# Encoder layer with seven-product matmuls, windowed attention and gated token mixing

A Trainium2 kernel in Tile, and a series of changes to it. Each change is traced through the code, then its result is given.

Large products run as sweeps of seven half-size products (`ORDER`). In each pass 48 matmuls take `wt` weights and `a` operands, both split into a high and a low part, and accumulate into one of two `ps` tiles. Most other work (weight loads, operand loads, `leave_product`, norms, attention, token mixing) is Python generators that `Line` resumes at modelled times while the program is being written. Each engine executes its instructions in the order in which they are issued this way. Data dependencies and slot releases are tracked automatically, and a tile's first write waits for a free slot of its tag; intermediate results go to DRAM scratch tiles.

## The inputs

The reference program's inputs, by name, type and shape:

~~~text
x_prompt: float32 [1, 1024, 2048]
x_sample: float32 [1, 512, 2048]
p_prompt: float32 [1, 1, 1024, 256]
p_sample: float32 [1, 1, 512, 256]
pre_norm_g: float32 [1, 2048]
w_in: float32 [1, 2048, 5632]
attn_sink: float32 [1, 8]
gmlp_ln_g: float32 [1, 1024]
gmlp_ln_b: float32 [1, 1024]
gmlp_ws: float32 [1, 8, 128, 128]
gmlp_bs: float32 [1, 8, 128]
w_out: float32 [1, 2048, 2048]
post_norm_g: float32 [1, 2048]
w_pe: float32 [1, 256, 2048]
w_pg: float32 [1, 2048, 2048]
~~~

## The kernel

This version passes the check below.

~~~python
import heapq
from contextlib import ExitStack
import concourse.bass as bass
import concourse.tile as tile
from concourse import mybir
from concourse.masks import make_identity
from concourse._compat import with_exitstack
F32 = mybir.dt.float32
F32R = mybir.dt.float32r
AF = mybir.ActivationFunctionType
ALU = mybir.AluOpType
P = 128
D = 2048
KT = D // P
T = 512
NH = 8
EPS = 1e-6
SCALE = float(P) ** -0.5
TOK = 1536
HT = TOK // 2
CH = HT // 2
NB = TOK // P
HB = HT // P
ORDER = (3, 5, 7, 1, 4, 2, 6)
A_OF = {1: (1, (0, 0), (1, 1)), 2: (1, (1, 0), (1, 1)), 3: (0, (0, 0)), 4: (0, (1, 1)),
        5: (1, (0, 0), (0, 1)), 6: (-1, (1, 0), (0, 0)), 7: (-1, (0, 1), (1, 1))}
B_OF = {1: (1, (0, 0), (1, 1)), 2: (0, (0, 0)), 3: (-1, (0, 1), (1, 1)), 4: (-1, (1, 0), (0, 0)),
        5: (0, (1, 1)), 6: (1, (0, 0), (0, 1)), 7: (1, (1, 0), (1, 1))}
class Line:
    def __init__(self):
        self.now = 0.0
        self.jobs = []
        self.count = 0
    def spawn(self, gen, after=0.0):
        self.count += 1
        heapq.heappush(self.jobs, (self.now + after, self.count, gen))
    def _step(self):
        due, c, gen = heapq.heappop(self.jobs)
        self.now = max(self.now, due)
        try:
            wait = next(gen)
            heapq.heappush(self.jobs, (max(self.now - 1.5, due) + wait, c, gen))
        except StopIteration:
            pass
    def spend(self, us):
        self.now += us
    def run_due(self):
        while self.jobs and self.jobs[0][0] <= self.now:
            self._step()
    def until(self, done):
        while not done():
            self._step()
def lazy(make):
    yield from make()
def when(done):
    while not done():
        yield 0.5
@with_exitstack
def tile_encoder_layer(ctx: ExitStack, tc: tile.TileContext, xT, pT, wall, pre_g, post_g, sink,
                       ln_g, ln_b, wsT, bs, cos, sin, mask, out):
    nc = tc.nc
    const = ctx.enter_context(tc.tile_pool(name="const", bufs=1))
    ap_ = ctx.enter_context(tc.tile_pool(name="ap", bufs=8))
    arp = ctx.enter_context(tc.tile_pool(name="arp", bufs=8))
    wtp = ctx.enter_context(tc.tile_pool(name="wtp", bufs=3))
    wrp = ctx.enter_context(tc.tile_pool(name="wrp", bufs=4))
    cp = ctx.enter_context(tc.tile_pool(name="cp", bufs=16))
    wk = ctx.enter_context(tc.tile_pool(name="wk", bufs=6))
    s4p = ctx.enter_context(tc.tile_pool(name="s4p", bufs=5))
    pp = ctx.enter_context(tc.tile_pool(name="pp", bufs=4))
    small = ctx.enter_context(tc.tile_pool(name="small", bufs=2))
    psm = ctx.enter_context(tc.tile_pool(name="psm", bufs=2, space=bass.MemoryType.PSUM))
    pss = ctx.enter_context(tc.tile_pool(name="pss", bufs=4, space=bass.MemoryType.PSUM))
    dram = ctx.enter_context(tc.tile_pool(name="dram", bufs=1, space=bass.MemoryType.DRAM))
    E = mybir.EngineType
    ctx.enter_context(tc.manual_schedule(engines={E.PE, E.DVE, E.Activation, E.Pool, E.SP}))
    line = Line()
    def work(name):
        return wk.tile([P, HT], F32, tag="wk", name=name)
    def four(name, shape=None, dt=F32):
        return s4p.tile(shape or [P, 1024], dt, tag="s4", name=name)
    def spare(name, yes):
        return arp.tile([P, HT], F32, tag="ar", name=name) if yes else work(name)
    def banks(name):
        return psm.tile([P, 2, T], F32, tag="ps", name=name)
    def side(name):
        return pss.tile([P, T], F32, tag="sd", name=name)
    def scratch(name, shape):
        return dram.tile(shape, F32, tag=name, name=name)
    def load(dst, src):
        nc.sync.dma_start(out=dst, in_=src)
    store = load
    ident = const.tile([P, P], F32, tag="ident", name="ident")
    make_identity(nc, ident)
    ones = const.tile([P, P], F32, tag="ones", name="ones")
    nc.vector.memset(ones, 1.0)
    nhalf = const.tile([P, HB], F32, tag="nhalf", name="nhalf")
    nc.vector.memset(nhalf, -0.5)
    def add(eng, o, a, b):
        eng.tensor_tensor(out=o, in0=a, in1=b, op=ALU.add)
    def sub(eng, o, a, b):
        eng.tensor_tensor(out=o, in0=a, in1=b, op=ALU.subtract)
    def mul(eng, o, a, b):
        eng.tensor_tensor(out=o, in0=a, in1=b, op=ALU.mult)
    V, G = nc.vector, nc.gpsimd
    def split_to(src, hi, lo, us=1.2):
        nc.scalar.activation(hi, src, AF.Copy)
        yield us
        sub(V, lo, src, hi.bitcast(F32))
    def halves(t):
        return t.rearrange("p (c x) -> p c x", c=2)
    def mm3(ps, l, r, start, stop, us):
        nc.tensor.matmul(ps, lhsT=l[0], rhs=r[0], start=start, stop=False)
        nc.tensor.matmul(ps, lhsT=l[0], rhs=r[1], start=False, stop=False)
        nc.tensor.matmul(ps, lhsT=l[1], rhs=r[0], start=False, stop=stop)
        line.spend(3 * us)
    def cols(c, n):
        return [("c", c + i) for i in range(n)]
    def grps(c, n, off=0):
        return [("g", c, off + i * P) for i in range(n)]
    w_k, w_v = grps(0, 2), grps(0, 2, 256)
    w_ga = cols(4, 4) + cols(12, 4)
    w_q = cols(8, 4) + cols(16, 4)
    w_u = cols(20, 4) + cols(36, 4)
    w_vg = grps(24, 4) + grps(28, 4)
    w_gg = cols(32, 4) + cols(40, 4)
    w_y = grps(44, 4) + cols(48, 12)
    w_pg = grps(62, 4) + cols(66, 12)
    C_PE = 60
    def load_w(dst, f, h):
        if f[0] == "c":
            load(dst, wall[f[1], :, h * 1024:(h + 1) * 1024])
            return
        for i in range(2):
            src = wall[f[1] + 2 * h + i].rearrange("p (k n) -> p k n", k=4)
            load(dst[:, i * 512:(i + 1) * 512].rearrange("p (k n) -> p k n", k=4),
                 src[:, :, f[2]:f[2] + P])
    class Sweep:
        def __init__(self, name, a, pairs, leave):
            self.name, self.a, self.pairs, self.leave = name, a, pairs, leave
            n = len(pairs)
            self.u, self.v = [None] * n, [None] * n
    weights, raw, operands, passes = {}, {}, {}, [0]
    def make_weights(j, sw, pr, i):
        nm = f"{sw.name}{pr}_{i}"
        sign, *quarters = B_OF[pr]
        rs = []
        for kh, n in quarters:
            r = wrp.tile([P, 1024], F32, tag="wr", name=f"wr{nm}_{n}{kh}")
            load_w(r, sw.pairs[i][n][0], kh)
            rs.append(r)
        yield 9.0
        if sign:
            (add if sign > 0 else sub)(G, rs[0], rs[0], rs[1])
            yield 3.5
        yield from when(lambda: passes[0] >= j - 2)
        w = wtp.tile([P, 2, 1024], F32R, tag="wt", name=f"wt{nm}")
        yield from split_to(rs[0], w[:, 0, :], w[:, 1, :])
        weights[j] = w
    def fetch_operand(s, sw, pr, k):
        nm = f"{sw.name}{pr}_{k}"
        sign, *quarters = A_OF[pr]
        rs = []
        for pool, tag, (th, kh) in zip((arp, wk), ("ar", "wk"), quarters):
            r = pool.tile([P, HT], F32, tag=tag, name=f"ar{nm}_{th}{kh}")
            load(r, sw.a[th][kh][k])
            rs.append(r)
        if sign:
            yield 9.0
            (add if sign > 0 else sub)(V, rs[0], rs[0], rs[1])
        raw[s, k] = rs[0]
    def split_operand(s, sw, pr, k):
        yield from when(lambda: (s, k) in raw)
        a = ap_.tile([P, 2, HT], F32R, tag="a", name=f"a{sw.name}{pr}_{k}")
        yield from split_to(raw.pop((s, k)), a[:, 0, :], a[:, 1, :], 1.0)
        operands[s, k] = a
    def leave_product(sw, pr, i, ps):
        nm = f"{sw.name}_{i}"
        p = ps[:, :, 0:CH]
        if pr == 3:
            sw.u[i] = cp.tile([P, HT], F32, tag="c", name=f"u{nm}")
            nc.scalar.activation(halves(sw.u[i]), p, AF.Copy)
            return
        if pr == 5:
            sw.v[i] = cp.tile([P, HT], F32, tag="c", name=f"v{nm}")
        u, v = halves(sw.u[i]), halves(sw.v[i])
        if pr == 7:
            sub(V, v, p, v)
            return
        if pr == 1:
            add(V, v, v, p)
            add(V, u, u, p)
            return
        n, h = {5: (1, 0), 4: (0, 0), 2: (0, 1), 6: (1, 1)}[pr]
        if pr == 5:
            nc.scalar.activation(v, p, AF.Copy)
            o = spare(f"o{nm}_{pr}", sw.name != "a" and i < 5)
            add(V, halves(o), u, p)
        elif pr == 4:
            o = spare(f"o{nm}_{pr}", i < 5)
            add(V, halves(o), v, p)
            nc.scalar.activation(v, p, AF.Copy)
        elif pr == 2:
            o = sw.v[i]
            add(V, v, v, p)
            sub(V, u, u, p)
        else:
            o = sw.u[i]
            add(V, u, u, p)
        yield 1.3
        yield from sw.leave(sw.pairs[i][n], h, o)
    def norm_job(acc, name, into):
        ps = side(f"ss_{name}")
        for t in range(HB):
            nc.tensor.matmul(ps[:, t:t + 1], lhsT=acc[:, t * P:(t + 1) * P], rhs=ones[:, 0:1],
                             start=True, stop=True)
        line.spend(0.5)
        yield 0.8
        col = small.tile([P, HB], F32, tag="rstd", name=f"rstd_{name}")
        V.tensor_scalar(out=col, in0=ps[:, 0:HB], scalar1=1.0 / D, scalar2=EPS,
                        op0=ALU.mult, op1=ALU.add)
        yield 0.4
        G.tensor_tensor(out=col, in0=col, in1=nhalf, op=ALU.pow)
        yield 2.0
        dg = work(f"dg_{name}")
        V.tensor_tensor(out=dg.rearrange("p (t q) -> p t q", t=HB),
                        in0=ident.unsqueeze(1).broadcast_to([P, HB, P]),
                        in1=col.unsqueeze(2).broadcast_to([P, HB, P]), op=ALU.mult)
        yield 2.0
        rb = four(f"rb_{name}")
        for c in range(2):
            ps = side(f"rb_{name}{c}")
            nc.tensor.matmul(ps[:, 0:CH], lhsT=ones, rhs=dg[:, c * CH:(c + 1) * CH], start=True, stop=True)
            line.spend(0.65)
            nc.scalar.activation(rb[:, c * CH:(c + 1) * CH], ps[:, 0:CH], AF.Copy)
        yield 0.8
        into.append(rb)
    def accumulate(acc, first, x, sq, eng):
        if first:
            nc.scalar.activation(acc[:, 0:HT], x, AF.Square)
            return
        nc.scalar.activation(sq, x, AF.Square)
        yield 1.2
        add(eng, acc[:, 0:HT], acc[:, 0:HT], sq)
    pre_sb = const.tile([P, KT], F32, tag="pre", name="pre_sb")
    pq, wpe, x0, x_acc, x_rb, x_sum = {}, {}, {}, [], [], [0, 0]
    def pe_operand(k, h):
        r = arp.tile([P, HT], F32, tag="ar", name=f"pr{k}_{h}")
        load(r, pT[k * P:(k + 1) * P, h * HT:(h + 1) * HT])
        yield 5.0
        a = ap_.tile([P, 2, HT], F32R, tag="a", name=f"pa{k}_{h}")
        yield from split_to(r, a[:, 0, :], a[:, 1, :], 1.0)
        pq[k, h] = a
    def pe_weights(i):
        r = wrp.tile([P, 1024], F32, tag="wr", name=f"wrpe{i}")
        load(r, wall[C_PE + i // 2, :, (i % 2) * 1024:(i % 2 + 1) * 1024])
        yield 4.5
        w = wtp.tile([P, 2, 1024], F32R, tag="wt", name=f"wtpe{i}")
        yield from split_to(r, w[:, 0, :], w[:, 1, :])
        wpe[i] = w
    def x0_tile(k):
        t = cp.tile([P, HT], F32, tag="c", name=f"x0_{k}")
        load(t, xT[k * P:(k + 1) * P, 0:HT])
        x0[k] = t
        yield 7.0 + 0.6 * k
        if k == 0:
            x_acc.append(four("accx0"))
        yield from accumulate(x_acc[0], k == 0, t, None if k == 0 else work(f"sq{k}"), G)
        x_sum[0] += 1
    def after(done, *gens):
        yield from when(done)
        for g in gens:
            line.spawn(g)
    post_sb = const.tile([P, KT], F32, tag="post", name="post_sb")
    sink_sb = const.tile([P, NH], F32, tag="sink", name="sink_sb")
    nsink = const.tile([P, NH], F32, tag="nsink", name="nsink")
    mask_sb = const.tile([P, 3 * P], F32, tag="mask", name="mask_sb")
    lng = const.tile([P, NH], F32, tag="lng", name="lng")
    lnb = const.tile([P, NH], F32, tag="lnb", name="lnb")
    tab = {}
    def load_late():
        load(post_sb, post_g)
        load(sink_sb, sink.partition_broadcast(P))
        load(mask_sb, mask)
        for t, src in ((lng, ln_g), (lnb, ln_b)):
            load(t, src.rearrange("o (h p) -> p (o h)", p=P))
        for nm, src in (("cos", cos), ("sin", sin)):
            tab[nm] = four(nm)
            load(tab[nm], src)
        yield 9.0
        V.tensor_scalar(out=nsink, in0=sink_sb, scalar1=-1.0, scalar2=None, op0=ALU.mult)
    pe_d = [[scratch(f"pe{j}_{h}", [P, HT]) for h in range(2)] for j in range(KT)]
    def leave_pe(j, h, ps):
        o = arp.tile([P, HT], F32, tag="ar", name=f"pe{j}_{h}")
        V.tensor_copy(out=halves(o), in_=ps[:, :, 0:CH])
        yield 1.6
        store(pe_d[j][h], o)
    line.spawn(pe_weights(0))
    for k in range(2):
        line.spawn(pe_operand(k, 0))
    for k in range(2):
        line.spawn(pe_operand(k, 1), 0.1)
    line.spawn(pe_weights(1), 0.2)
    line.run_due()
    line.spend(0.3)
    line.run_due()
    load(pre_sb, pre_g)
    for k in range(KT):
        line.spawn(x0_tile(k), 0.1)
    line.spawn(after(lambda: x_sum[0] == KT, lazy(lambda: norm_job(x_acc[0], "x0", x_rb))), 20.0)
    def embed():
        for j in range(16):
            line.until(lambda: j // 4 in wpe)
            if j in (1, 6):
                line.spawn(pe_weights(2 + j // 4))
            if j == 8:
                line.spawn(load_late())
            if j == 12:
                line.spawn(make_weights(1, *items[1]))
            w = wpe[j // 4]
            for h in range(2):
                line.until(lambda: (0, h) in pq and (1, h) in pq)
                ps = banks(f"pspe{j}_{h}")
                for k in range(2):
                    a = (j % 4) * 256 + k * P
                    for c in range(2):
                        mm3(ps[:, c, 0:CH], [w[:, s, a:a + P] for s in range(2)],
                            [pq[k, h][:, s, c * CH:(c + 1) * CH] for s in range(2)], k == 0, k == 1, 0.1733)
                    line.run_due()
                line.spawn(leave_pe(j, h, ps), 0.1)
    hn = [[[scratch(f"h{t}{q}_{k}", [P, HT]) for k in range(8)] for q in range(2)] for t in range(2)]
    def normed(t, k, rb):
        V.scalar_tensor_tensor(out=t, in0=t, scalar=pre_sb[:, k:k + 1], in1=rb[:, 0:HT],
                               op0=ALU.mult, op1=ALU.mult)
    def quarters(tile_of):
        return [[[tile_of(8 * q + k, t) for k in range(8)] for q in range(2)] for t in range(2)]
    a_x = quarters(lambda k, t: hn[t][k // 8][k % 8])
    embedded = []
    def first_operand(k):
        if k >= 4:
            yield from when(lambda: embedded)
        raw[0, k] = x0[k]
        yield from split_operand(0, sweeps[0], 3, k)
    def x0_normed():
        yield from when(lambda: x_rb)
        for k in range(KT):
            normed(x0[k], k, x_rb[0])
            if k < 8:
                line.spawn(first_operand(k), 1.3)
            yield 2.2
            store(hn[0][k // 8][k % 8], x0[k])
    q_d = [[scratch(f"q{g}_{h}", [4, P, HT]) for h in range(2)] for g in range(2)]
    k_d = [scratch(f"k{g}", [P, TOK]) for g in range(2)]
    v_d = [scratch(f"v{g}", [NB, P, P]) for g in range(2)]
    vg_d = [scratch(f"vg{h}", [HB, P, 1024]) for h in range(2)]
    gu_d = [[scratch(f"gu{i}_{h}", [P, HT]) for h in range(2)] for i in range(8)]
    gum_d = [[scratch(f"gum{i}_{h}", [P, HT]) for h in range(2)] for i in range(8)]
    at_d = [[scratch(f"at{g}_{h}", [4, P, HT]) for h in range(2)] for g in range(2)]
    m1 = [[scratch(f"ma{i}_{h}", [P, HT]) for h in range(2)] for i in range(8)]
    m2 = [[scratch(f"mm{i}_{h}", [P, HT]) for h in range(2)] for i in range(8)]
    y_d = [[scratch(f"y{k}_{h}", [P, HT]) for h in range(2)] for k in range(KT)]
    x2_d = [[scratch(f"x2{k}_{h}", [P, HT]) for h in range(2)] for k in range(KT)]
    y_acc, y_rb, y_sum = [None, None], [[], []], [0, 0]
    attended, mixed = set(), set()
    vg_left, qkv_left = [0, 0], [0]
    def rope(o, h, dst, name):
        b = work(f"rb{name}")
        segs = ((0, HT, 0),) if h == 0 else ((0, 256, HT), (256, HT, 0))
        for s, e, p in segs:
            c, sn = tab["cos"][:, p:p + e - s], tab["sin"][:, p:p + e - s]
            mul(V, b[0:64, s:e], o[64:128, s:e], sn[64:128])
            mul(V, b[64:128, s:e], o[0:64, s:e], sn[0:64])
            mul(G, o[:, s:e], o[:, s:e], c)
        yield 4.5
        add(G, o, o, b)
        yield 3.0
        store(dst, o)
        qkv_left[0] += 1
    def turned(o, name, dst, left, i):
        t = work(f"tn{name}")
        for c in range(2):
            ps = side(f"tn{name}{c}")
            for j in range(3):
                s = c * CH + j * P
                nc.tensor.transpose(ps[:, j * P:(j + 1) * P], o[:, s:s + P], ident)
            line.spend(0.33)
            nc.scalar.activation(t[:, c * CH:(c + 1) * CH], ps[:, 0:CH], AF.Copy)
        yield 2.5
        store(dst, t.rearrange("p (t d) -> p t d", t=HB))
        left[i] += 1
    come = {}
    def prepare(f, h, early):
        kind, i = f[1], f[2]
        nm = f"{kind}{i}_{h}"
        if kind == "ga":
            line.until(lambda: all((i // 4, n) in attended for n in range(h * HB, (h + 1) * HB)))
            t = come[kind, i, h] = spare(f"at{nm}", early)
            load(t, at_d[i // 4][h][i % 4])
        elif kind == "gg":
            line.until(lambda: all((h, c) in mixed for c in range(2)))
            t = come[kind, i, h] = spare(f"gm{nm}", early)
            load(t, gum_d[i][h])
        elif kind == "pg":
            t, x = come[kind, i, h] = spare(f"lp{nm}", early), four(f"lx{nm}")
            load(t, pe_d[i][h])
            load(x[:, 0:HT], x2_d[i][h])
    def leave(f, h, o):
        kind, i = f[1], f[2]
        nm = f"{kind}{i}_{h}"
        if kind == "q":
            yield from rope(o, h, q_d[i // 4][h][i % 4], nm)
        elif kind == "k":
            yield from rope(o, h, k_d[i][:, h * HT:(h + 1) * HT], nm)
        elif kind == "v":
            yield 3.0
            yield from turned(o, nm, v_d[i][h * HB:(h + 1) * HB].rearrange("t p d -> p t d"), qkv_left, 0)
        elif kind == "vg":
            nc.scalar.activation(o, o, AF.Gelu)
            yield 5.0
            yield from turned(o, nm, vg_d[h][:, :, i * P:(i + 1) * P].rearrange("t p d -> p t d"), vg_left, h)
        elif kind == "u":
            nc.scalar.activation(o, o, AF.Gelu)
            yield 1.8
            store(gu_d[i][h], o)
        elif kind in ("ga", "gg"):
            nc.scalar.activation(o, o, AF.Silu)
            yield 1.2
            mul(V, o, o, come.pop((kind, i, h)))
            yield 1.8
            store((m1 if kind == "ga" else m2)[i][h], o)
        elif kind == "y":
            if y_acc[h] is None:
                y_acc[h] = four(f"accy{h}")
                yield from accumulate(y_acc[h], True, o, None, V)
            else:
                yield from accumulate(y_acc[h], False, o, work(f"sqy{nm}"), V)
            y_sum[h] += 1
            store(y_d[i][h], o)
        elif kind == "pg":
            t, x = come.pop((kind, i, h))
            nc.scalar.activation(o, o, AF.Sigmoid)
            yield 1.2
            mul(V, o, o, t)
            yield 1.5
            add(G, o, o, x[:, 0:HT])
            yield 3.0
            store(out[i * P:(i + 1) * P, h * HT:(h + 1) * HT], o)
    def span_of(n):
        lo, hi = (0, 8) if n < 8 else (8, 12)
        return max(lo, n - 1), min(hi, n + 2)
    def attend_qk(g, n, into):
        b0, b1 = span_of(n)
        w = (b1 - b0) * P
        nm = f"{g}_{n}"
        h, off = n // HB, (n % HB) * P
        r = [work(f"aq{nm}"), work(f"ak{nm}")]
        load(r[0][:, 0:512].rearrange("p (i t) -> p i t", i=4),
             q_d[g][h][:, :, off:off + P].rearrange("i p t -> p i t"))
        load(r[1][:, 0:w], k_d[g][:, b0 * P:b1 * P])
        yield 9.0
        q = four(f"qs{nm}", [P, 2, 512], F32R)
        ks = four(f"ks{nm}", [P, 2, 512], F32R)
        nc.scalar.activation(q[:, 0, :], r[0][:, 0:512], AF.Copy)
        nc.scalar.activation(ks[:, 0, 0:w], r[1][:, 0:w], AF.Copy)
        yield 0.8
        sub(V, q[:, 1, :], r[0][:, 0:512], q[:, 0, :].bitcast(F32))
        yield 0.6
        sub(V, ks[:, 1, 0:w], r[1][:, 0:w], ks[:, 0, 0:w].bitcast(F32))
        yield 1.2
        into.append((q, ks))
    def attend_v(g, n, into):
        b0, b1 = span_of(n)
        w = (b1 - b0) * P
        nm = f"{g}_{n}"
        r = work(f"av{nm}")
        load(r[:, 0:w].rearrange("p (b d) -> p b d", b=b1 - b0), v_d[g][b0:b1].rearrange("b p d -> p b d"))
        yield 9.0
        vs = four(f"vs{nm}", [P, 2, 512], F32R)
        yield from split_to(r[:, 0:w], vs[:, 0, 0:w], vs[:, 1, 0:w], 0.8)
        yield 0.8
        into.append(vs)
    def attend(g, n, got):
        b0, b1 = span_of(n)
        m0 = (b0 - n + 1) * P
        nb = b1 - b0
        w = nb * P
        nm = f"{g}_{n}"
        h, off = n // HB, (n % HB) * P
        yield from when(lambda: got)
        q, ks = got.pop()
        mx = small.tile([P, 4], F32, tag="mx", name=f"mx{nm}")
        sm = small.tile([P, 4], F32, tag="sm", name=f"sm{nm}")
        es = small.tile([P, 4], F32, tag="es", name=f"es{nm}")
        gv = []
        line.spawn(attend_v(g, n, gv), 1.0)
        ss, ps_ = [], []
        def reduce(i):
            hd = 4 * g + i
            p = pp.tile([P, 3 * P], F32, tag="p", name=f"p{nm}_{i}")
            V.tensor_tensor_reduce(out=p[:, 0:w], in0=ss[i][:, 0:w], in1=mask_sb[:, m0:m0 + w],
                                   op0=ALU.add, op1=ALU.min, scale=-SCALE,
                                   scalar=nsink[:, hd:hd + 1], accum_out=mx[:, i:i + 1])
            ps_.append(p)
        def expo(i):
            nc.scalar.activation(ps_[i][:, 0:w], ps_[i][:, 0:w], AF.Exp, scale=-1.0, bias=mx[:, i:i + 1],
                                 accum_out=sm[:, i:i + 1])
        for i in range(6):
            if i < 4:
                ss.append(side(f"s{nm}_{i}"))
                mm3(ss[i][:, 0:w], [q[:, x, i * P:(i + 1) * P] for x in range(2)],
                    [ks[:, x, 0:w] for x in range(2)], True, True, w / 2400. + 0.0133)
            if 1 <= i < 5:
                reduce(i - 1)
            if i >= 2:
                expo(i - 2)
            yield 1.0
        add(V, es, mx, sink_sb[:, 4 * g:4 * g + 4])
        yield 0.3
        nc.scalar.activation(es, es, AF.Exp)
        yield 0.6
        add(V, sm, sm, es)
        V.reciprocal(out=sm, in_=sm)
        yield 0.6
        for i in range(4):
            nc.scalar.activation(ps_[i][:, 0:w], ps_[i][:, 0:w], AF.Copy, scale=sm[:, i:i + 1])
        yield 4.0
        pts = {}
        def turn(b):
            tp = side(f"t{nm}_{b}")
            for i in range(4):
                nc.tensor.transpose(tp[:, i * P:(i + 1) * P], ps_[i][:, b * P:(b + 1) * P], ident)
            line.spend(0.43)
            yield 0.4
            pt = pts[b] = four(f"pt{nm}_{b}", [P, 2, 512], F32R)
            yield from split_to(tp, pt[:, 0, :], pt[:, 1, :], 0.9)
        def weigh(b):
            mm3(o, [vs[:, x, b * P:(b + 1) * P] for x in range(2)],
                [pts[b][:, x, :] for x in range(2)], b == 0, b == nb - 1, 0.2266)
        yield from turn(0)
        yield from turn(1)
        yield from when(lambda: gv)
        vs = gv[0]
        yield 2.0
        o = side(f"o{nm}")
        weigh(0)
        if nb > 2:
            yield from turn(2)
            yield 2.0
        for b in range(1, nb):
            weigh(b)
        yield 0.8
        t = work(f"ao{nm}")
        nc.scalar.activation(t[:, 0:512], o, AF.Copy)
        yield 1.5
        store(at_d[g][h][:, :, off:off + P].rearrange("i p t -> p i t"),
              t[:, 0:512].rearrange("p (i t) -> p i t", i=4))
        attended.add((g, n))
    def attention(h):
        jobs = [(g, n) for n in range(h * HB, (h + 1) * HB) for g in range(2)]
        got = [[] for _ in jobs]
        line.spawn(attend_qk(*jobs[0], got[0]))
        yield 12.0
        for i, jb in enumerate(jobs):
            if i + 1 < len(jobs):
                line.spawn(attend_qk(*jobs[i + 1], got[i + 1]), 10.0)
            yield from attend(*jb, got[i])
    def mix_tables():
        tab["ws"], tab["bt"] = four("ws"), four("bt")
        load(tab["ws"], wsT)
        b = four("bs_b")
        load(b, bs.partition_broadcast(P))
        yield 9.0
        for j in range(2):
            ps = side(f"wsum{j}")
            nc.tensor.matmul(ps, lhsT=ones, rhs=tab["ws"][:, j * 512:(j + 1) * 512], start=True, stop=True)
            line.spend(0.87)
            yield 1.0
            for i in range(4):
                hd = 4 * j + i
                s = slice(hd * P, (hd + 1) * P)
                V.scalar_tensor_tensor(out=tab["bt"][:, s], in0=ps[:, i * P:(i + 1) * P],
                                       scalar=lnb[:, hd:hd + 1], in1=b[:, s], op0=ALU.mult, op1=ALU.add)
    def mixing(h, c):
        vn = []
        for t in range(3):
            z = four(f"vn{h}{c}{t}")
            load(z, vg_d[h][3 * c + t])
            vn.append(z)
        yield 7.0
        nm = f"{h}{c}"
        mv = small.tile([P, 3, 2], F32, tag="mv", name=f"mv{nm}")
        rv = small.tile([P, 3], F32, tag="rv", name=f"rv{nm}")
        for t, z in enumerate(vn):
            sb = small.tile([P, 2, 6], F32, tag="st", name=f"st{nm}{t}")
            for hf in range(2):
                V.bn_stats(out=sb[:, hf, :], in_=z[:, hf * 512:(hf + 1) * 512])
            V.bn_aggr(out=mv[:, t, :], in_=sb)
            V.tensor_scalar(out=rv[:, t:t + 1], in0=mv[:, t, 1:2], scalar1=EPS, scalar2=None, op0=ALU.add)
            yield 1.8
        G.tensor_tensor(out=rv, in0=rv, in1=nhalf[:, 0:3], op=ALU.pow)
        yield 2.0
        for t, z in enumerate(vn):
            V.tensor_scalar(out=z, in0=z, scalar1=mv[:, t, 0:1], scalar2=rv[:, t:t + 1],
                            op0=ALU.subtract, op1=ALU.mult)
            yield 1.2
        for hd in range(8):
            line.spawn(mix_head(h, c, hd, vn))
            yield 5.0
        yield from when(lambda: mix_count.get((h, c)) == 8)
        mixed.add((h, c))
    mix_count = {}
    def mix_head(h, c, hd, vn):
        s = slice(hd * P, (hd + 1) * P)
        g = pp.tile([P, 3 * P], F32, tag="p", name=f"gm{h}{c}{hd}")
        load(g, gu_d[hd][h][:, c * CH:(c + 1) * CH])
        yield 7.0
        ps = side(f"mx{h}{c}{hd}")
        for t in range(3):
            nc.tensor.matmul(ps[:, t * P:(t + 1) * P], lhsT=vn[t][:, s], rhs=tab["ws"][:, s],
                             start=True, stop=True)
        line.spend(0.66)
        yield 0.5
        m = pp.tile([P, 3 * P], F32, tag="p", name=f"mx{h}{c}{hd}")
        V.scalar_tensor_tensor(out=m.rearrange("p (t q) -> p t q", t=3),
                               in0=ps[:, 0:CH].rearrange("p (t q) -> p t q", t=3),
                               scalar=lng[:, hd:hd + 1],
                               in1=tab["bt"][:, s].unsqueeze(1).broadcast_to([P, 3, P]),
                               op0=ALU.mult, op1=ALU.add)
        yield 0.9
        mul(V, m, m, g)
        yield 1.5
        store(gum_d[hd][h][:, c * CH:(c + 1) * CH], m)
        mix_count[h, c] = mix_count.get((h, c), 0) + 1
    def small_jobs():
        yield from when(lambda: qkv_left[0] == 24)
        yield from attention(0)
        yield from mix_tables()
        for h in range(2):
            yield from when(lambda: vg_left[h] == 8)
            for c in range(2):
                yield from mixing(h, c)
        yield from attention(1)
    def tagged(ws, kind):
        return [(w, kind, i) for i, w in enumerate(ws)]
    tk, tv, tq = tagged(w_k, "k"), tagged(w_v, "v"), tagged(w_q, "q")
    tvg, tu = tagged(w_vg, "vg"), tagged(w_u, "u")
    tga, tgg = tagged(w_ga, "ga"), tagged(w_gg, "gg")
    ty, tpg = tagged(w_y, "y"), tagged(w_pg, "pg")
    vgu = list(zip(tvg, tu))
    m_ = [m1, m2]
    a_y = quarters(lambda k, t: m_[k // 8][k % 8][t])
    a_p = quarters(lambda k, t: x2_d[k][t])
    sweeps = [
        Sweep("a", a_x, [tuple(tk), tuple(tv)] + [tuple(tq[2 * i:2 * i + 2]) for i in range(4)] + vgu[0:2], leave),
        Sweep("b", a_x, vgu[2:8], leave),
        Sweep("c", a_x, list(zip(tgg, tga)), leave),
        Sweep("y", a_y, [(ty[i], ty[i + 8]) for i in range(8)], leave),
        Sweep("p", a_p, [(tpg[i], tpg[i + 8]) for i in range(8)], leave),
    ]
    todo = {}
    def along(name, pr, i, gen, after=0.0):
        todo.setdefault((name, pr, i), []).append((gen, after))
    def x1_squares(k):
        t = work(f"x1_{k}")
        load(t, xT[k * P:(k + 1) * P, HT:TOK])
        yield 9.0
        if k == 0:
            x_acc.append(four("accx1"))
        yield from accumulate(x_acc[1], k == 0, t, t, G)
        x_sum[1] += 1
        if x_sum[1] == KT:
            line.spawn(norm_job(x_acc[1], "x1", x_rb), 2.5)
    def x1_normed(k):
        t = work(f"xb{k}") if k < 12 else cp.tile([P, HT], F32, tag="c", name=f"xb{k}")
        load(t, xT[k * P:(k + 1) * P, HT:TOK])
        if k >= 8:
            r = arp.tile([P, HT], F32, tag="ar", name=f"ara7_{k - 8}")
            load(r, a_x[0][1][k - 8])
        yield 9.0
        yield from when(lambda: len(x_rb) > 1)
        normed(t, k, x_rb[1])
        yield 1.4
        if k >= 8:
            sub(V, r, r, t)
            raw[2, k - 8] = r
        store(hn[1][k // 8][k % 8], t)
    for k in range(KT):
        along("a", 3, k // 2, x1_squares(k), 4.0 * (k % 2))
    for k in range(8):
        along("a", 5, 2 + (k + 4) % 8 // 2, x1_normed(8 + k), 4.0 * (k % 2))
        along("a", 1, k, x1_normed(k))
    def x2_tile(k, h, direct=None):
        y = four(f"y{k}_{h}")
        x = work(f"x{k}_{h}") if direct is None else arp.tile([P, HT], F32, tag="ar", name=f"x{k}_{h}")
        load(y[:, 0:HT], y_d[k][h])
        load(x, xT[k * P:(k + 1) * P, h * HT:(h + 1) * HT])
        yield 9.0
        yield from when(lambda: y_rb[h])
        V.scalar_tensor_tensor(out=y[:, 0:HT], in0=y[:, 0:HT], scalar=post_sb[:, k:k + 1],
                               in1=y_rb[h][0][:, 0:HT], op0=ALU.mult, op1=ALU.mult)
        yield 2.0
        add(V, x, x, y[:, 0:HT])
        if direct is not None:
            raw[direct, k] = x
        yield 1.8
        store(x2_d[k][h], x)
    S_P = 4 * len(ORDER)
    for h in range(2):
        name = ("y", 2, 0) if h == 0 else ("p", 3, 0)
        along(*name, after(lambda h=h: y_sum[h] == KT, lazy(lambda h=h: norm_job(y_acc[h], f"y{h}", y_rb[h]))), 1.0)
    for k in range(8):
        along("y", 2, 1 + k * 7 // 8, x2_tile(8 + k, 0), 2.0)
        along("y", 6, k, x2_tile(k, 0, S_P))
        along("p", 3, 1 + k * 7 // 8, x2_tile(8 + k, 1), 2.0)
        along("p", 1, k, x2_tile(k, 1))
    segs = [(sw, pr) for sw in sweeps for pr in ORDER]
    items = [(sw, pr, i) for sw, pr in segs for i in range(len(sw.pairs))]
    made_along = {(0, k) for k in range(8)} | {(2, k) for k in range(8)} | {(S_P, k) for k in range(8)}
    line.spawn(make_weights(0, *items[0]), 34.0)
    line.spawn(x0_normed(), 25.0)
    embed()
    pq.clear()
    embedded.append(True)
    line.spawn(make_weights(2, *items[2]))
    j = 0
    for s, (sw, pr) in enumerate(segs):
        n = len(sw.pairs)
        out_of = {5: (1, 0), 4: (0, 0), 2: (0, 1), 6: (1, 1)}.get(pr)
        for i in range(n):
            if j + 3 < len(items):
                line.spawn(make_weights(j + 3, *items[j + 3]), 1.5)
            if out_of:
                prepare(sw.pairs[i][out_of[0]], out_of[1], 0 < i < 3)
            for gen, due in todo.get((sw.name, pr, i), ()):
                line.spawn(gen, due)
            for k in range(8):
                if s + 1 < len(segs) and k * n // 8 == i and (s + 1, k) not in made_along:
                    line.spawn(fetch_operand(s + 1, *segs[s + 1], k), 0.6 + 4.0 * (k * n % 8 >= 4))
            line.run_due()
            line.until(lambda: j in weights)
            w = weights.pop(j)
            ps = banks(f"ps{sw.name}{pr}_{i}")
            for k in range(8):
                line.until(lambda: (s, k) in operands)
                a = operands[s, k]
                for c in range(2):
                    mm3(ps[:, c, 0:CH], [w[:, x, k * P:(k + 1) * P] for x in range(2)],
                        [a[:, x, c * CH:(c + 1) * CH] for x in range(2)], k == 0, k == 7, 0.1733)
                    line.run_due()
                if i == n - 1:
                    del operands[s, k], a
                    if s + 1 < len(segs):
                        line.spawn(split_operand(s + 1, *segs[s + 1], k), 0.2)
                line.run_due()
            line.spawn(leave_product(sw, pr, i, ps), 0.2)
            del w, ps
            j += 1
            passes[0] = j
        if pr == ORDER[-1] and sw.name == "a":
            line.spawn(small_jobs())
    line.until(lambda: not line.jobs)
def _columns(w):
    n = w.shape[1] // P
    return w.reshape(KT, P, n, P).transpose(2, 1, 0, 3).reshape(n, P, KT * P)
def _groups(w):
    n = w.shape[1] // T
    return w.reshape(4, 4, P, n, T).transpose(3, 0, 2, 1, 4).reshape(4 * n, P, 4 * T)
def kernel(**inputs):
    import numpy as np
    import concourse.bacc as _bacc
    from concourse.bass_utils import run_bass_kernel_spmd as _run
    a = {k: np.asarray(v) for k, v in inputs.items()}
    xT = np.ascontiguousarray(np.concatenate([a["x_prompt"][0], a["x_sample"][0]], 0).T)
    pT = np.ascontiguousarray(np.concatenate([a["p_prompt"][0, 0], a["p_sample"][0, 0]], 0).T)
    w_in, w_out, w_pe, w_pg = a["w_in"][0], a["w_out"][0], a["w_pe"][0], a["w_pg"][0]
    q, ga = _columns(w_in[:, 0:1024]), _columns(w_in[:, 1536:2560])
    u, gg = _columns(w_in[:, 2560:3584]), _columns(w_in[:, 4608:5632])
    parts = [_groups(w_in[:, 1024:1536]), ga[0:4], q[0:4], ga[4:8], q[4:8], u[0:4],
             _groups(w_in[:, 3584:4608]), gg[0:4], u[4:8], gg[4:8]]
    parts += [_groups(w_out[:, 0:512]), _columns(w_out[:, 512:])]
    parts.append(w_pe.reshape(2, P, 2, 8, P).transpose(2, 1, 3, 0, 4).reshape(2, P, 2048))
    parts += [_groups(w_pg[:, 0:512]), _columns(w_pg[:, 512:])]
    wall = np.ascontiguousarray(np.concatenate(parts, 0))
    e = np.arange(0, P, 2, dtype=np.float32) / np.float32(P)
    inv = (np.float32(1.0) / (10000.0 ** e.astype(np.float64)).astype(np.float32)).astype(np.float32)
    ang = (np.arange(1024, dtype=np.float32)[None, :] * inv[:, None]).astype(np.float64)
    c, s = np.cos(ang).astype(np.float32), np.sin(ang).astype(np.float32)
    cos = np.ascontiguousarray(np.concatenate([c, c], 0))
    sin = np.ascontiguousarray(np.concatenate([s, -s], 0))
    d = np.arange(P)[:, None] + P - np.arange(3 * P)[None, :]
    mask = np.where(np.abs(d) <= P, 0.0, -1e30).astype(np.float32)
    cn = np.ascontiguousarray
    arrays = {
        "xT": xT, "pT": pT, "wall": wall,
        "pre_g": cn(a["pre_norm_g"][0].reshape(KT, P).T),
        "post_g": cn(a["post_norm_g"][0].reshape(KT, P).T),
        "sink": cn(a["attn_sink"][0].reshape(1, NH)),
        "ln_g": cn(a["gmlp_ln_g"][0].reshape(1, 1024)),
        "ln_b": cn(a["gmlp_ln_b"][0].reshape(1, 1024)),
        "wsT": cn(a["gmlp_ws"][0].transpose(2, 0, 1).reshape(P, NH * P)),
        "bs": cn(a["gmlp_bs"][0].reshape(1, NH * P)),
        "cos": cos, "sin": sin, "mask": mask,
    }
    nc = _bacc.Bacc("TRN2", target_bir_lowering=False, num_devices=1)
    args = [nc.dram_tensor(n, v.shape, F32, kind="ExternalInput").ap() for n, v in arrays.items()]
    args.append(nc.dram_tensor("outT", (D, 3 * T), F32, kind="ExternalOutput").ap())
    with tile.TileContext(nc, schedule_with_timeline_sim=True) as tc:
        tile_encoder_layer(tc, *args)
    r = _run(nc, [arrays], core_ids=[0])
    o = np.asarray(r.results[0]["outT"]).T
    return cn(o[0:1024])[None], cn(o[1024:1536])[None]
~~~

## The check

Each version is built for the chip and then run in the instruction-level simulator with its race detector on. The run must end, and the outputs must be finite and agree with the reference within bounds. A version can fail by a data race (a PSUM bank conflict among them), a semaphore race, a deadlock, NaN or inf, wrong values, a read of memory that it has not written, or a refusal by the build. The simulator fills memory that was never written with NaN and refuses most reads of bytes that still belong to an earlier tile. Tile gives a tile its slot at its first write; tiles of one tag take their slots in the order in which the code first writes them, while other ready work may be reordered; a deadlock over slots is found when the kernel is built.

## Change 1, to the kernel above

~~~diff
--- before.py
+++ after.py
@@ -39,7 +39,7 @@
         self.now = max(self.now, due)
         try:
             wait = next(gen)
-            heapq.heappush(self.jobs, (max(self.now - 1.5, due) + wait, c, gen))
+            heapq.heappush(self.jobs, (max(self.now, due) + wait, c, gen))
         except StopIteration:
             pass
     def spend(self, us):
@@ -153,7 +153,6 @@
         if sign:
             (add if sign > 0 else sub)(G, rs[0], rs[0], rs[1])
             yield 3.5
-        yield from when(lambda: passes[0] >= j - 2)
         w = wtp.tile([P, 2, 1024], F32R, tag="wt", name=f"wt{nm}")
         yield from split_to(rs[0], w[:, 0, :], w[:, 1, :])
         weights[j] = w
~~~

The change makes `Line._step` requeue a job from `max(self.now, due)` instead of up to 1.5 earlier, and drops the wait on `passes[0] >= j - 2` in `make_weights`. Two things are to be checked: whether each `wt` tile's first write needs no slot held by a pass whose matmuls are issued later, and whether the retimed jobs' `wk` and `s4` tiles get slots without circular waits.

The loop calls `line.spawn(make_weights(j + 3, *items[j + 3]), 1.5)`, then `prepare`, and only then issues the pass's 48 matmuls. In sweep "c" at `pr` 6, `prepare` steps the line until `attended` holds (0, 6) to (0, 11). The 90 passes since `small_jobs` was spawned take 749 and the jobs' own `line.spend` calls add at most 143: 892. The yields and spends of `small_jobs` up to (0, 11) sum to 881; without the 1.5 credit each yield also rounds up to the sweep's next 0.52 step, which carries it past 930.

So pass 0 is unissued while the jobs run on. Passes 0, 1 and 2 own the three `wt` slots; 14.0 after its spawn, pass 3's `nc.scalar.activation(hi, src, AF.Copy)` needs pass 0's. Pass 0's matmuls are queued behind the `turn` transposes of (0, 11), which read `ps_` from Activation copies queued behind that write. Neither queue moves.

For `s4`, `attend` needs five of five, with `turn(2)` after `weigh(0)`; its `wk` tiles are four of six.

Verdict: it deadlocks.

Result: the version deadlocked.

~~~text
DeadlockException: Deadlock detected!
Tile wtc6_3_13752 (needed by I-13753, InstActivation from kernel.py::107) is waiting for a slot of tag 'wt' of pool 'wtp' (bufs=3); all of that tag's slots are held by wtc6_0_13501, wtc6_1_13633, wtc6_2_13699.
If the tiles on a line above must be live at the same time, raise bufs= for their tag or give some of them another tag.
  line 806, in kernel: with tile.TileContext(nc, schedule_with_timeline_sim=True) as tc:
~~~

## Change 2, to the kernel above

This one passes the check and is taken as given; a later change starts from it.

~~~diff
--- before.py
+++ after.py
@@ -586,50 +586,47 @@
             z = four(f"vn{h}{c}{t}")
             load(z, vg_d[h][3 * c + t])
             vn.append(z)
-        yield 7.0
-        nm = f"{h}{c}"
-        mv = small.tile([P, 3, 2], F32, tag="mv", name=f"mv{nm}")
-        rv = small.tile([P, 3], F32, tag="rv", name=f"rv{nm}")
+        yield 9.0
         for t, z in enumerate(vn):
-            sb = small.tile([P, 2, 6], F32, tag="st", name=f"st{nm}{t}")
+            nm = f"{h}{c}{t}"
+            sb = small.tile([P, 2, 6], F32, tag="st", name=f"st{nm}")
+            mv = small.tile([P, 2], F32, tag="mv", name=f"mv{nm}")
+            rv = small.tile([P, 1], F32, tag="rv", name=f"rv{nm}")
             for hf in range(2):
                 V.bn_stats(out=sb[:, hf, :], in_=z[:, hf * 512:(hf + 1) * 512])
-            V.bn_aggr(out=mv[:, t, :], in_=sb)
-            V.tensor_scalar(out=rv[:, t:t + 1], in0=mv[:, t, 1:2], scalar1=EPS, scalar2=None, op0=ALU.add)
-            yield 1.8
-        G.tensor_tensor(out=rv, in0=rv, in1=nhalf[:, 0:3], op=ALU.pow)
-        yield 2.0
-        for t, z in enumerate(vn):
-            V.tensor_scalar(out=z, in0=z, scalar1=mv[:, t, 0:1], scalar2=rv[:, t:t + 1],
+            V.bn_aggr(out=mv, in_=sb)
+            V.tensor_scalar(out=rv, in0=mv[:, 1:2], scalar1=EPS, scalar2=None, op0=ALU.add)
+            yield 2.0
+            G.tensor_tensor(out=rv, in0=rv, in1=nhalf[:, 0:1], op=ALU.pow)
+            yield 3.0
+            V.tensor_scalar(out=z, in0=z, scalar1=mv[:, 0:1], scalar2=rv[:, 0:1],
                             op0=ALU.subtract, op1=ALU.mult)
-            yield 1.2
+        yield 3.0
         for hd in range(8):
             line.spawn(mix_head(h, c, hd, vn))
-            yield 5.0
+            yield 3.0
         yield from when(lambda: mix_count.get((h, c)) == 8)
         mixed.add((h, c))
     mix_count = {}
     def mix_head(h, c, hd, vn):
         s = slice(hd * P, (hd + 1) * P)
-        g = pp.tile([P, 3 * P], F32, tag="p", name=f"gm{h}{c}{hd}")
-        load(g, gu_d[hd][h][:, c * CH:(c + 1) * CH])
-        yield 7.0
+        m = work(f"mx{h}{c}{hd}")
+        load(m[:, CH:HT], gu_d[hd][h][:, c * CH:(c + 1) * CH])
         ps = side(f"mx{h}{c}{hd}")
         for t in range(3):
             nc.tensor.matmul(ps[:, t * P:(t + 1) * P], lhsT=vn[t][:, s], rhs=tab["ws"][:, s],
                              start=True, stop=True)
         line.spend(0.66)
         yield 0.5
-        m = pp.tile([P, 3 * P], F32, tag="p", name=f"mx{h}{c}{hd}")
-        V.scalar_tensor_tensor(out=m.rearrange("p (t q) -> p t q", t=3),
+        V.scalar_tensor_tensor(out=m[:, 0:CH].rearrange("p (t q) -> p t q", t=3),
                                in0=ps[:, 0:CH].rearrange("p (t q) -> p t q", t=3),
                                scalar=lng[:, hd:hd + 1],
                                in1=tab["bt"][:, s].unsqueeze(1).broadcast_to([P, 3, P]),
                                op0=ALU.mult, op1=ALU.add)
-        yield 0.9
-        mul(V, m, m, g)
+        yield 7.0
+        mul(V, m[:, 0:CH], m[:, 0:CH], m[:, CH:HT])
         yield 1.5
-        store(gum_d[hd][h][:, c * CH:(c + 1) * CH], m)
+        store(gum_d[hd][h][:, c * CH:(c + 1) * CH], m[:, 0:CH])
         mix_count[h, c] = mix_count.get((h, c), 0) + 1
     def small_jobs():
         yield from when(lambda: qkv_left[0] == 24)
~~~

## Change 3, to the kernel above

~~~diff
--- before.py
+++ after.py
@@ -262,10 +262,11 @@
         t = cp.tile([P, HT], F32, tag="c", name=f"x0_{k}")
         load(t, xT[k * P:(k + 1) * P, 0:HT])
         x0[k] = t
-        yield 7.0 + 0.6 * k
+        yield 7.0 + 1.2 * k
         if k == 0:
             x_acc.append(four("accx0"))
-        yield from accumulate(x_acc[0], k == 0, t, None if k == 0 else work(f"sq{k}"), G)
+        yield from accumulate(x_acc[0], k == 0, t, None if k == 0 else work(f"sq{k}"), V)
+        yield 1.5
         x_sum[0] += 1
     def after(done, *gens):
         yield from when(done)
@@ -292,12 +293,15 @@
     pe_d = [[scratch(f"pe{j}_{h}", [P, HT]) for h in range(2)] for j in range(KT)]
     def leave_pe(j, h, ps):
         o = arp.tile([P, HT], F32, tag="ar", name=f"pe{j}_{h}")
-        V.tensor_copy(out=halves(o), in_=ps[:, :, 0:CH])
+        if h:
+            V.tensor_copy(out=halves(o), in_=ps[:, :, 0:CH])
+        else:
+            nc.scalar.activation(halves(o), ps[:, :, 0:CH], AF.Copy)
         yield 1.6
         store(pe_d[j][h], o)
+    line.spawn(pe_operand(0, 0))
     line.spawn(pe_weights(0))
-    for k in range(2):
-        line.spawn(pe_operand(k, 0))
+    line.spawn(pe_operand(1, 0))
     for k in range(2):
         line.spawn(pe_operand(k, 1), 0.1)
     line.spawn(pe_weights(1), 0.2)
@@ -335,7 +339,7 @@
     def quarters(tile_of):
         return [[[tile_of(8 * q + k, t) for k in range(8)] for q in range(2)] for t in range(2)]
     a_x = quarters(lambda k, t: hn[t][k // 8][k % 8])
-    embedded = []
+    embedded, x_stored = [], [0]
     def first_operand(k):
         if k >= 4:
             yield from when(lambda: embedded)
~~~

The change slows `x0_tile` and moves its sums to `V`, splits `leave_pe` between Activation and `V`, loads the first operand before the weights, and adds an unused `x_stored`. Two things are to be checked: whether every `hn[0]` store in `x0_normed` is issued before a `fetch_operand` or `x1_normed` load of it, and whether each `ps` in `embed` is emptied before its slot is rewritten.

`embed()` starts at line time 6.0 and issues 32 groups of 12 matmuls, 2.08 each, so it ends after 72. `x0_tile(15)` finishes at 0.4 + 25.0 + 1.2 + 1.5 = 28.1, and the 6.0 of yields in `norm_job` put `x_rb` before 37. `x0_normed` then stores a tile every 2.2: k = 8 by 57, k = 15 by 73. Lags under 1.5 do not add up, because `_step` requeues from `max(self.now - 1.5, due)`. The first `fetch_operand` loads `hn[0][0][0]` and `hn[0][1][0]` 0.6 into the first sweep pass, and later k follow 8.3 apart. `x1_normed` reads `a_x[0][1][k - 8]` one segment later, in `pr` 5. Every store is issued before its load.

`banks` has two slots. `leave_pe` is spawned 0.1 after a group's last matmul and issued at the next `line.run_due()`, six matmuls into the following group, which uses the other slot. One instruction reads both banks, on Activation for `h` 0 and on `V` for `h` 1, and the slot's next matmul, two groups on, waits for that reader. `x_stored` is never read.

Verdict: it passes the check.

Result: the version passed the check.

## Change 4, to the kernel above

~~~diff
--- before.py
+++ after.py
@@ -39,7 +39,7 @@
         self.now = max(self.now, due)
         try:
             wait = next(gen)
-            heapq.heappush(self.jobs, (max(self.now - 1.5, due) + wait, c, gen))
+            heapq.heappush(self.jobs, (max(self.now, due) + wait, c, gen))
         except StopIteration:
             pass
     def spend(self, us):
@@ -153,7 +153,6 @@
         if sign:
             (add if sign > 0 else sub)(G, rs[0], rs[0], rs[1])
             yield 3.5
-        yield from when(lambda: passes[0] >= j - 2)
         w = wtp.tile([P, 2, 1024], F32R, tag="wt", name=f"wt{nm}")
         yield from split_to(rs[0], w[:, 0, :], w[:, 1, :])
         weights[j] = w
@@ -746,7 +745,6 @@
                 for c in range(2):
                     mm3(ps[:, c, 0:CH], [w[:, x, k * P:(k + 1) * P] for x in range(2)],
                         [a[:, x, c * CH:(c + 1) * CH] for x in range(2)], k == 0, k == 7, 0.1733)
-                    line.run_due()
                 if i == n - 1:
                     del operands[s, k], a
                     if s + 1 < len(segs):
~~~

The change drops the 1.5 backdating in `Line._step`, the `passes` wait in `make_weights`, and the `line.run_due()` after each `mm3` of the main loop. Two things are to be checked: whether `wk` and `s4` tiles of the retimed jobs get slots without circular waits, and whether each `wt` tile's first write needs no slot held by a pass whose matmuls are issued later.

During `attention(1)` one `attend` keeps `vs`, two `pt` and the next job's `q` and `ks` in `s4`, five of five slots; the third `pt` is written in `turn(2)`, after `weigh(0)` has read the first. Its `wk` tiles are `aq`, `ak`, `av` and `ao`, four of six.

A `wt` tile is freed by its pass's 48 matmuls. The sweep now resumes jobs every 1.04, with no credit for lateness, so each yield of `small_jobs` rounds up to such a step, and its 881 of yields and spends up to (0, 11) stretch past 980. Sweep "c" reaches `pr` 6 by 892: 90 passes of 8.32 plus 143 spent by jobs. There `prepare` waits for `attended` with pass 0 unissued, while `make_weights` for pass 3 completes its 1.5 + 9.0 + 3.5.

Its `nc.scalar.activation(hi, src, AF.Copy)` finds passes 0, 1 and 2 in all three slots and waits for pass 0's matmuls. Those follow the `turn` transposes on the tensor queue, and the transposes need `ps_` from Activation copies queued behind that write: a circle.

Verdict: it deadlocks.

Result: the version deadlocked.

~~~text
DeadlockException: Deadlock detected!
Tile wtc6_3_13480 (needed by I-13481, InstActivation from kernel.py::107) is waiting for a slot of tag 'wt' of pool 'wtp' (bufs=3); all of that tag's slots are held by wtc6_0_13259, wtc6_1_13384, wtc6_2_13438.
If the tiles on a line above must be live at the same time, raise bufs= for their tag or give some of them another tag.
  line 805, in kernel: with tile.TileContext(nc, schedule_with_timeline_sim=True) as tc:
~~~

## Change 5, on top of change 2

~~~diff
--- before.py
+++ after.py
@@ -39,7 +39,7 @@
         self.now = max(self.now, due)
         try:
             wait = next(gen)
-            heapq.heappush(self.jobs, (max(self.now - 1.5, due) + wait, c, gen))
+            heapq.heappush(self.jobs, (max(self.now, due) + wait, c, gen))
         except StopIteration:
             pass
     def spend(self, us):
@@ -79,8 +79,6 @@
         return wk.tile([P, HT], F32, tag="wk", name=name)
     def four(name, shape=None, dt=F32):
         return s4p.tile(shape or [P, 1024], dt, tag="s4", name=name)
-    def spare(name, yes):
-        return arp.tile([P, HT], F32, tag="ar", name=name) if yes else work(name)
     def banks(name):
         return psm.tile([P, 2, T], F32, tag="ps", name=name)
     def side(name):
@@ -140,7 +138,7 @@
             self.name, self.a, self.pairs, self.leave = name, a, pairs, leave
             n = len(pairs)
             self.u, self.v = [None] * n, [None] * n
-    weights, raw, operands, passes = {}, {}, {}, [0]
+    weights, raw, operands, fresh = {}, {}, {}, {}
     def make_weights(j, sw, pr, i):
         nm = f"{sw.name}{pr}_{i}"
         sign, *quarters = B_OF[pr]
@@ -153,7 +151,6 @@
         if sign:
             (add if sign > 0 else sub)(G, rs[0], rs[0], rs[1])
             yield 3.5
-        yield from when(lambda: passes[0] >= j - 2)
         w = wtp.tile([P, 2, 1024], F32R, tag="wt", name=f"wt{nm}")
         yield from split_to(rs[0], w[:, 0, :], w[:, 1, :])
         weights[j] = w
@@ -162,8 +159,10 @@
         sign, *quarters = A_OF[pr]
         rs = []
         for pool, tag, (th, kh) in zip((arp, wk), ("ar", "wk"), quarters):
-            r = pool.tile([P, HT], F32, tag=tag, name=f"ar{nm}_{th}{kh}")
-            load(r, sw.a[th][kh][k])
+            r = fresh.pop((sw.name, pr, th, kh, k), None)
+            if r is None:
+                r = pool.tile([P, HT], F32, tag=tag, name=f"ar{nm}_{th}{kh}")
+                load(r, sw.a[th][kh][k])
             rs.append(r)
         if sign:
             yield 9.0
@@ -194,10 +193,10 @@
         n, h = {5: (1, 0), 4: (0, 0), 2: (0, 1), 6: (1, 1)}[pr]
         if pr == 5:
             nc.scalar.activation(v, p, AF.Copy)
-            o = spare(f"o{nm}_{pr}", sw.name != "a" and i < 5)
+            o = work(f"o{nm}_{pr}")
             add(V, halves(o), u, p)
         elif pr == 4:
-            o = spare(f"o{nm}_{pr}", i < 5)
+            o = work(f"o{nm}_{pr}")
             add(V, halves(o), v, p)
             nc.scalar.activation(v, p, AF.Copy)
         elif pr == 2:
@@ -389,19 +388,19 @@
         store(dst, t.rearrange("p (t d) -> p t d", t=HB))
         left[i] += 1
     come = {}
-    def prepare(f, h, early):
+    def prepare(f, h):
         kind, i = f[1], f[2]
         nm = f"{kind}{i}_{h}"
         if kind == "ga":
             line.until(lambda: all((i // 4, n) in attended for n in range(h * HB, (h + 1) * HB)))
-            t = come[kind, i, h] = spare(f"at{nm}", early)
+            t = come[kind, i, h] = work(f"at{nm}")
             load(t, at_d[i // 4][h][i % 4])
         elif kind == "gg":
             line.until(lambda: all((h, c) in mixed for c in range(2)))
-            t = come[kind, i, h] = spare(f"gm{nm}", early)
+            t = come[kind, i, h] = work(f"gm{nm}")
             load(t, gum_d[i][h])
         elif kind == "pg":
-            t, x = come[kind, i, h] = spare(f"lp{nm}", early), four(f"lx{nm}")
+            t, x = come[kind, i, h] = work(f"lp{nm}"), four(f"lx{nm}")
             load(t, pe_d[i][h])
             load(x[:, 0:HT], x2_d[i][h])
     def leave(f, h, o):
@@ -668,23 +667,20 @@
         if x_sum[1] == KT:
             line.spawn(norm_job(x_acc[1], "x1", x_rb), 2.5)
     def x1_normed(k):
-        t = work(f"xb{k}") if k < 12 else cp.tile([P, HT], F32, tag="c", name=f"xb{k}")
+        t = work(f"xb{k}")
         load(t, xT[k * P:(k + 1) * P, HT:TOK])
-        if k >= 8:
-            r = arp.tile([P, HT], F32, tag="ar", name=f"ara7_{k - 8}")
-            load(r, a_x[0][1][k - 8])
         yield 9.0
         yield from when(lambda: len(x_rb) > 1)
         normed(t, k, x_rb[1])
-        yield 1.4
         if k >= 8:
-            sub(V, r, r, t)
-            raw[2, k - 8] = r
+            fresh["a", 7, 1, 1, k - 8] = t
+            line.spawn(fetch_operand(2, *segs[2], k - 8))
+        yield 1.8
         store(hn[1][k // 8][k % 8], t)
     for k in range(KT):
         along("a", 3, k // 2, x1_squares(k), 4.0 * (k % 2))
     for k in range(8):
-        along("a", 5, 2 + (k + 4) % 8 // 2, x1_normed(8 + k), 4.0 * (k % 2))
+        along("a", 5, 2 + k // 2, x1_normed(8 + k), 4.0 * (k % 2))
         along("a", 1, k, x1_normed(k))
     def x2_tile(k, h, direct=None):
         y = four(f"y{k}_{h}")
@@ -727,12 +723,12 @@
             if j + 3 < len(items):
                 line.spawn(make_weights(j + 3, *items[j + 3]), 1.5)
             if out_of:
-                prepare(sw.pairs[i][out_of[0]], out_of[1], 0 < i < 3)
+                prepare(sw.pairs[i][out_of[0]], out_of[1])
             for gen, due in todo.get((sw.name, pr, i), ()):
                 line.spawn(gen, due)
             for k in range(8):
-                if s + 1 < len(segs) and k * n // 8 == i and (s + 1, k) not in made_along:
-                    line.spawn(fetch_operand(s + 1, *segs[s + 1], k), 0.6 + 4.0 * (k * n % 8 >= 4))
+                if s + 1 < len(segs) and n - 6 + k // 2 == i and (s + 1, k) not in made_along:
+                    line.spawn(fetch_operand(s + 1, *segs[s + 1], k), 0.6 + 4.0 * (k % 2))
             line.run_due()
             line.until(lambda: j in weights)
             w = weights.pop(j)
@@ -743,7 +739,6 @@
                 for c in range(2):
                     mm3(ps[:, c, 0:CH], [w[:, x, k * P:(k + 1) * P] for x in range(2)],
                         [a[:, x, c * CH:(c + 1) * CH] for x in range(2)], k == 0, k == 7, 0.1733)
-                    line.run_due()
                 if i == n - 1:
                     del operands[s, k], a
                     if s + 1 < len(segs):
@@ -752,7 +747,6 @@
             line.spawn(leave_product(sw, pr, i, ps), 0.2)
             del w, ps
             j += 1
-            passes[0] = j
         if pr == ORDER[-1] and sw.name == "a":
             line.spawn(small_jobs())
     line.until(lambda: not line.jobs)
~~~

The change removes `spare`, the `passes` gate, the 1.5 backdating and one `line.run_due()`, reschedules fetches, and hands `x1_normed` tiles to `fetch_operand` through `fresh`. Two things are to be checked: whether `wk` tiles kept in `fresh` are released without needing loads queued behind a load that awaits their slot, and whether each `wt` first write needs no slot held by a pass issued later.

From its load, an `xb` tile with `k >= 8` waits 9.0 for `normed` and 9.0 more in `fetch_operand` before `V` subtracts it: at least 18.0 in `wk`. Count from the start of pass 2 at `pr` 5; it takes 8.98, with 0.66 spent by `turned`. `xb8` to `xb12` are loaded at 0, 4.2, 9.0, 13.1 and 17.3. Pass 2's `o` is written at 10.0, and `rope` stores it at 20.4.

Pass 3's `leave_product` runs at 18.3, and `add(V, halves(o), u, p)` needs a seventh slot of six. The five `xb` tiles wait for subtracts queued on `V` behind this add. Pass 2's `o` waits for its `store`, which on the SP queue follows the store of `xb10`, whose `normed` is also behind the add. `V` waits for itself.

A `wt` first write comes at least 10.5 after its spawn in pass j, after that pass's matmuls, and `prepare` never waits in sweep "a". In sweep "c" it steps the line with a pass unissued and the gate gone, a second risk, but `V` stops earlier.

Verdict: it deadlocks.

Result: the version deadlocked.

~~~text
DeadlockException: Deadlock detected!
Tile oa_3_5_1949 (needed by I-1950, InstTensorTensor from kernel.py::98) is waiting for a slot of tag 'wk' of pool 'wk' (bufs=6); all of that tag's slots are held by oa_2_5_1874, xb10_1862, xb11_1906, xb12_1938, xb8_1788, xb9_1825.
Tile psa5_5_2018 (needed by I-2019, InstMatmult from kernel.py::111) is waiting for a slot of tag 'ps' of pool 'psm' (bufs=2); all of that tag's slots are held by psa5_3_1864, psa5_4_1940.
If the tiles on a line above must be live at the same time, raise bufs= for their tag or give some of them another tag.
  line 798, in kernel: with tile.TileContext(nc, schedule_with_timeline_sim=True) as tc:
~~~

## Change 6, to the kernel above

~~~diff
--- before.py
+++ after.py
@@ -39,7 +39,7 @@
         self.now = max(self.now, due)
         try:
             wait = next(gen)
-            heapq.heappush(self.jobs, (max(self.now - 1.5, due) + wait, c, gen))
+            heapq.heappush(self.jobs, (max(self.now, due) + wait, c, gen))
         except StopIteration:
             pass
     def spend(self, us):
@@ -140,7 +140,7 @@
             self.name, self.a, self.pairs, self.leave = name, a, pairs, leave
             n = len(pairs)
             self.u, self.v = [None] * n, [None] * n
-    weights, raw, operands, passes = {}, {}, {}, [0]
+    weights, raw, operands = {}, {}, {}
     def make_weights(j, sw, pr, i):
         nm = f"{sw.name}{pr}_{i}"
         sign, *quarters = B_OF[pr]
@@ -153,7 +153,6 @@
         if sign:
             (add if sign > 0 else sub)(G, rs[0], rs[0], rs[1])
             yield 3.5
-        yield from when(lambda: passes[0] >= j - 2)
         w = wtp.tile([P, 2, 1024], F32R, tag="wt", name=f"wt{nm}")
         yield from split_to(rs[0], w[:, 0, :], w[:, 1, :])
         weights[j] = w
@@ -746,7 +745,6 @@
                 for c in range(2):
                     mm3(ps[:, c, 0:CH], [w[:, x, k * P:(k + 1) * P] for x in range(2)],
                         [a[:, x, c * CH:(c + 1) * CH] for x in range(2)], k == 0, k == 7, 0.1733)
-                    line.run_due()
                 if i == n - 1:
                     del operands[s, k], a
                     if s + 1 < len(segs):
@@ -755,7 +753,6 @@
             line.spawn(leave_product(sw, pr, i, ps), 0.2)
             del w, ps
             j += 1
-            passes[0] = j
         if pr == ORDER[-1] and sw.name == "a":
             line.spawn(small_jobs())
     line.until(lambda: not line.jobs)
~~~

The change drops the 1.5 backdating in `Line._step`, the `make_weights` wait together with all `passes` bookkeeping, and the `line.run_due()` after each `mm3` of the main loop. Two things are to be checked: whether `make_weights` writes no `wt` tile whose slot awaits matmuls not yet issued while `prepare` steps the line, and whether `wk` and `s4` tiles get slots without circular waits.

`make_weights` for pass j + 3 is spawned ahead of `prepare` for pass j, and with `passes` gone only line time separates its write from pass j's 48 matmuls. In sweep "c" at `pr` 6, `prepare` needs (0, 6) to (0, 11) in `attended`. The sweep gets there by 892: 90 passes of 8.32, plus 143 spent by jobs. `small_jobs` needs 881 of yields and spends, each yield now rounded up to a 1.04 step without credit, and passes 980.

In that wait pass 3's weights are ready after 14.0. The tiles of passes 0, 1 and 2 fill `wtp`, so the Activation copy in `split_to` waits for pass 0's matmuls. The Trainium skill's PSUM page gives ScalarE a strict FIFO and matmuls program order. The remaining `turn` transposes stand before pass 0's matmuls and need `ps_`, scaled by Activation instructions behind the blocked copy. Each queue waits for the other.

`s4` needs `vs`, two `pt`, `q` and `ks`, five of five, as `weigh(0)` precedes `turn(2)`; `attend` takes four of six `wk`.

Verdict: it deadlocks.

Result: the version deadlocked.

~~~text
DeadlockException: Deadlock detected!
Tile wtc6_3_13480 (needed by I-13481, InstActivation from kernel.py::107) is waiting for a slot of tag 'wt' of pool 'wtp' (bufs=3); all of that tag's slots are held by wtc6_0_13259, wtc6_1_13384, wtc6_2_13438.
If the tiles on a line above must be live at the same time, raise bufs= for their tag or give some of them another tag.
  line 804, in kernel: with tile.TileContext(nc, schedule_with_timeline_sim=True) as tc:
~~~
